# A change to a kernel

A Trainium2 kernel in raw Bass. Each change is traced through the code before it is run; then its result is given, and at the end why.

## The inputs

From the reference program:

~~~python
D_MODEL = 2048
BATCH = 1
SEQ = 1024
DEPTH = 1
HEAD_DIM = 64
MIX_WIDTH = D_MODEL
A_WIDTH = 3 * MIX_WIDTH // 8
A_HEADS = A_WIDTH // HEAD_DIM
DILATED_BRANCHES = ((128, 1), (512, 4), (2048, 16))
BAND_BLOCK = 128
B_WIDTH = MIX_WIDTH // 4
B_HEADS = B_WIDTH // HEAD_DIM
FOX_BLOCK = 128
C_VWIDTH = MIX_WIDTH - A_WIDTH - B_WIDTH
C_HEADS = 4
C_DV = C_VWIDTH // C_HEADS
C_DK = C_DV // 2
C_KWIDTH = C_HEADS * C_DK
GATE_RANK = 16
GATE_TEMP = 16.0
GLA_CHUNK = 64
RMS_EPS = 1e-6
IN_SPLITS = (A_WIDTH, A_WIDTH, A_WIDTH, A_WIDTH,
             B_WIDTH, B_WIDTH, B_WIDTH, B_WIDTH, B_HEADS,
             C_KWIDTH, C_KWIDTH, C_VWIDTH, C_VWIDTH, GATE_RANK)
IN_WIDTH = int(sum(IN_SPLITS))
SPLIT_IDX = [int(i) for i in np.cumsum(IN_SPLITS)[:-1]]
kernel_name = "hymba_style_dilated_fox_gla_hybrid"
_drawn_inputs = setup_inputs
def setup_inputs(seed: int = 0) -> dict:
    key = jax.random.key(seed)
    ks = jax.random.split(key, 13)
    nrm = jax.random.normal
    f32 = jnp.float32
    x = nrm(ks[0], (BATCH, SEQ, D_MODEL), f32)
    norm_g = 1.0 + 0.02 * nrm(ks[1], (DEPTH, D_MODEL), f32)
    w_in = nrm(ks[2], (DEPTH, D_MODEL, IN_WIDTH), f32) * D_MODEL ** -0.5
    a_q_gain = 1.0 + 0.02 * nrm(ks[3], (DEPTH, HEAD_DIM), f32)
    a_k_gain = 1.0 + 0.02 * nrm(ks[4], (DEPTH, HEAD_DIM), f32)
    b_q_gain = 1.0 + 0.02 * nrm(ks[5], (DEPTH, HEAD_DIM), f32)
    b_k_gain = 1.0 + 0.02 * nrm(ks[6], (DEPTH, HEAD_DIM), f32)
    fox_bias = (jnp.linspace(0.0, 6.0, B_HEADS, dtype=f32)[None, :]
                + 0.1 * nrm(ks[7], (DEPTH, B_HEADS), f32))
    gla_gate_up = nrm(ks[8], (DEPTH, GATE_RANK, C_KWIDTH), f32) * GATE_RANK ** -0.5
    gla_gate_bias = 0.1 * nrm(ks[9], (DEPTH, C_KWIDTH), f32)
    gla_out_gain = 1.0 + 0.02 * nrm(ks[10], (DEPTH, C_DV), f32)
    w_out = nrm(ks[11], (DEPTH, MIX_WIDTH, D_MODEL), f32) * MIX_WIDTH ** -0.5
    return {"x": x, "norm_g": norm_g, "w_in": w_in, "a_q_gain": a_q_gain,
            "a_k_gain": a_k_gain, "b_q_gain": b_q_gain, "b_k_gain": b_k_gain,
            "fox_bias": fox_bias, "gla_gate_up": gla_gate_up, "gla_gate_bias": gla_gate_bias,
            "gla_out_gain": gla_out_gain, "w_out": w_out}
def setup_inputs(seed=0):
    import zlib
    import numpy as np
    out = dict(_drawn_inputs(seed))
    spreads = {}
    factors = {'norm_g': 3.716,
     'a_q_gain': 8.0,
     'a_k_gain': 8.0,
     'b_q_gain': 8.0,
     'b_k_gain': 8.0,
     'gla_gate_bias': 3.785,
     'gla_out_gain': 8.0}
    for name, (base, spread) in spreads.items():
        noise = np.random.default_rng([zlib.crc32(name.encode()), seed]).standard_normal(out[name].shape)
        drawn = base * np.exp(spread * noise) if base else spread * noise
        out[name] = __import__('jax').numpy.asarray(drawn.astype(out[name].dtype))
    for name, factor in factors.items():
        out[name] = (out[name] * factor).astype(out[name].dtype)
    return out
~~~

## The kernel

This version passes the check below. Parts that the changes do not touch are left out, as marked.

~~~python
import concourse.bass as bass
from concourse import mybir
from contextlib import ExitStack
P = 128
SEQ = 1024
D_MODEL = 2048
KT = D_MODEL // P
NT = SEQ // P
HALF = 512
HEAD = 64
A_WIDTH = 768
B_WIDTH = 512
# ... lines 13 to 19 left out
A_PAIRS = A_WIDTH // P
B_PAIRS = B_WIDTH // P
# ... lines 22 to 32 left out
HALF_JOBS = 4
AHEAD = HALF_JOBS // 2
# ... lines 35 to 37 left out
PAIR_GROUPS = 4
# ... lines 39 to 44 left out
S_LOOP_B = S_B0 + PAIR_GROUPS
S_LAST_Z = S_LOOP_B + PAIR_GROUPS * (B_PAIRS - 1)
GROUPS = S_LAST_Z + 1
PAIRS = A_PAIRS + B_PAIRS
LAST = PAIRS - 1
Q_OUT = 4 * (GROUPS + AHEAD)
# ... lines 51 to 64 left out
GATE_HI, GATE_LO, GATE_HI_AGAIN, GATE_ROWS = 0, 32, 64, 64 + RANK
GATE_COLS = SEQ + C_K
SLOTS = 8 * PAIR_GROUPS
SLOT_SCORE = [1, 3, 4, 6, 8, 10, 11, 13, 16, 18, 19, 21, 23, 25, 27, 28]
SLOT_SCALE = [s + 1 for s in SLOT_SCORE]
SLOT_TURN = [s + 2 for s in SLOT_SCORE]
SLOT_PRODUCT = [min(s + 2, after) for s, after in zip(SLOT_TURN, SLOT_TURN[1:] + [SLOTS])]
SLOT_VALUES, SLOT_STACK1, SLOT_BOUND, SLOT_GATE, SLOT_SILU, SLOT_GATED = (0, 1), 2, 4, 5, 7, 8
VALUES_OF_FIRST = (3, 4)
LAST_BOUND, LAST_GATE, LAST_SILU = 15, 16, 18
SLOT_SQUARE = (14, 16, 20, 22)
SLOT_ROOT = (18, 24)
SLOT_STACK0 = 26
# ... lines 78 to 87 stand in the diff
    out += [("turn", j) for j in range(ITEMS) if SLOT_TURN[j] == slot]
    out += [("scale", j) for j in range(ITEMS) if SLOT_SCALE[j] == slot]
    out += [("score", j) for j in range(ITEMS) if SLOT_SCORE[j] == slot]
    out += [("stack1", 0)] * (slot == SLOT_STACK1) + [("bound", 0)] * (slot == SLOT_BOUND)
    out += [("gate", 0)] * (slot == SLOT_GATE) + [("silu", 0)] * (slot == SLOT_SILU)
    out += [("gated", 0)] * (slot == SLOT_GATED)
    if last_pair(pair):
        out += [("last bound", 0)] * (slot == LAST_BOUND) + [("last gate", 0)] * (slot == LAST_GATE)
        out += [("last silu", 0)] * (slot == LAST_SILU)
    out += [("sum", m) for m in range(4) if SLOT_SQUARE[m] + 1 == slot]
    out += [("root", i) for i in range(2) if SLOT_ROOT[i] == slot]
    out += [("square", m) for m in range(4) if SLOT_SQUARE[m] == slot]
    out += [("stack0", 0)] * (slot == SLOT_STACK0)
# ... lines 101 to 115 left out
def early_at(slot):
    return [n for n in range(EARLY) if EARLY_SLOT[n] == slot]
def first_pair(pair):
    return isinstance(pair, int) and pair == 0
def last_pair(pair):
    return isinstance(pair, int) and pair == LAST
# ... lines 122 to 125 left out
def build(nc, x, norm_g, w_in, a_q_gain, a_k_gain, b_q_gain, b_k_gain, fox_bias,
# ... lines 127 to 132 left out
    mixed = nc.dram_tensor("mixed_scratch", (D_MODEL, SEQ), F32, kind="Internal").ap()
# ... lines 134 to 136 left out
    with ExitStack() as ctx:
        def sb(name, shape, dt=F32, scope=ctx):
            return scope.enter_context(nc.sbuf_tensor(name, shape, dt))
        def sem(name):
            return ctx.enter_context(nc.semaphore(name))
# ... lines 142 to 150 left out
        act_hi = sb("act_hi", [P, KT, SEQ], F32R)
        act_lo = sb("act_lo", [P, KT, SEQ], F32R)
# ... lines 153 to 219 left out
        raw = sb("raw", [P, 2, SEQ], scope=pairs)
# ... lines 221 to 227 left out
        vz = sb("vz", [P, SEQ], scope=pairs)
        q_st = sb("q_st", [P, 2, SEQ], F32R, scope=pairs)
        gates = ExitStack()
        last_gate = sb("last_gate", [P, SEQ], scope=gates)
        gates.close()
        k_hi = sb("k_hi", [P, 2, SEQ], F32R, scope=pairs)
        k_lo = sb("k_lo", [P, 2, SEQ], F32R, scope=pairs)
        v_st = sb("v_st", [P, 2, NT, P], F32R, scope=pairs)
        prob = sb("prob", [P, 2, SEQ], scope=pairs)
        pt_hi = sb("pt_hi", [P, SEQ], F32R, scope=pairs)
        pt_lo = sb("pt_lo", [P, SEQ], F32R, scope=pairs)
        o_full = sb("o_full", [P, SEQ], scope=pairs)
        pairs.close()
        sq_wide = sq[:, :, :].rearrange("p a b -> p (a b)")
        last = ExitStack()
        _held = sb("held", [P, 2, SEQ], scope=last)
# ... lines 244 to 249 stand in the diff
            sem(n) for n in "consts levels_ready eps_ready gains_in small_in g_in rounded_consts".split())
        x_squared, x_logged, x_rooted, x_normed, x_turned, x_hi_done, x_lo_done = (
            sem(n) for n in "x_squared x_logged x_rooted x_normed x_turned x_hi_done x_lo_done".split())
        dist_chain, ws_hi_done, ws_lo_done, small_done, small_out, small_saved, lf_step, c_done = (
            sem(n) for n in "dist_chain ws_hi_done ws_lo_done small_done small_out small_saved lf_step c_done".split())
        c_saved, k_zeroed = sem("c_saved"), sem("k_zeroed")
        hi_done, lo_done, quarter_done, half_done, evac_done = (
            sem(n) for n in "hi_done lo_done quarter_done half_done evac_done".split())
        q_in, k_in, v_in, z_in, sq_done, sq_lo_done, ssq_done = (
            sem(n) for n in "q_in k_in v_in z_in sq_done sq_lo_done ssq_done ".split())
        normed, qh_done, ql_done, kh_done, k_other_done, kl_done, v_turned, vh_done = (
            sem(n) for n in "normed qh_done ql_done kh_done k_other_done kl_done v_turned vh_done".split())
        vl_done, z_bounded, gate_chain, sigmoid_done, silu_done, ssq_logged, root_done = (
            sem(n) for n in "vl_done z_bounded gate_chain sigmoid_done silu_done ssq_logged root_done".split())
        s_done, masked, exp_done, recip_done, prob_done, t_done, pth_done, ptl_done = (
            sem(n) for n in "s_done masked exp_done recip_done prob_done t_done pth_done ptl_done".split())
        pv_done, o_moved, o_summed, o_done, mixed_saved = (
            sem(n) for n in "pv_done o_moved o_summed o_done mixed_saved".split())
        gla_rank_in, gla_up_in, gla_bias_in, gla_q_in, gla_k_in, gla_v_in, gla_z_in, gla_saved = (
            sem(n) for n in "gla_rank_in gla_up_in gla_bias_in gla_q_in gla_k_in gla_v_in gla_z_in gla_saved".split())
        gla_gate, gla_sum, gla_abs, gla_exp, gla_log, gla_min, gla_a, gla_scan = (
            sem(n) for n in "gla_gate gla_sum gla_abs gla_exp gla_log gla_min gla_a gla_scan".split())
        gla_scaled = sem("gla_scaled")
        gate_zeroed, gate_in, gate_rounded, gate_lows, gate_saved = (
            sem(n) for n in "gate_zeroed gate_in gate_rounded gate_lows gate_saved".split())
        gla_diag, gla_zero, gla_diff, gla_decay, gla_ql, gla_kl, gla_lv, gla_put = (
            sem(n) for n in "gla_diag gla_zero gla_diff gla_decay gla_ql gla_kl gla_lv gla_put".split())
        gla_vt, gla_vcopy, gla_eb, gla_qe, gla_ldiff, gla_le, gla_ke, gla_kt = (
            sem(n) for n in "gla_vt gla_vcopy gla_eb gla_qe gla_ldiff gla_le gla_ke gla_kt".split())
        gla_kcopy, gla_ds, gla_state = (
            sem(n) for n in "gla_kcopy gla_ds gla_state".split())
        gla_o, gla_ocopy, gla_osq, gla_ln, gla_rstd, gla_norm, gla_ot, gla_ez = (
            sem(n) for n in "gla_o gla_ocopy gla_osq gla_ln gla_rstd gla_norm gla_ot gla_ez".split())
        gla_zb, gla_sigmoid, gla_silu, gla_out = (
            sem(n) for n in "gla_zb gla_sigmoid gla_silu gla_out".split())
        mix_hi, mix_lo, out_ready, out_summed, partial_ready, partial_summed = (
            sem(n) for n in "mix_hi mix_lo out_ready out_summed partial_ready partial_summed".split())
        bias_in = [sem("bias_landed0"), sem("bias_landed1")]
        w_in_sem = [sem("w_landed0"), sem("w_landed1")]
# ... lines 289 to 295 stand in the diff
        @block.sync
        def _(sp):
            def load_quarter(s, kq, col):
                sp.wait_ge(lo_done, 4 * (s + AHEAD) + kq - 1)
                load_weights(kq, col)
            def load_weights(kq, col):
                sp.dma_start(w_raw[:, kq % 2, :].rearrange("p (k c) -> p k c", k=4),
                             w_in_k[:, 4 * kq:4 * kq + 4, bass.ds(col, P)]).then_inc(w_in_sem[kq % 2], 16)
            def load_rows(dst, row, n, name):
                sp.dma_start(dst, proj[bass.ds(row, n), :]).then_inc(name, 16)
            def saved(s):
                for th in range(2):
                    sp.wait_ge(proj_saved[th], 16 * (s + 1))
            def load_x(t):
# ... lines 310 to 353 left out
            with sp.Fori(AHEAD, C_ALONE) as s:
                for kq in range(4):
                    load_quarter(s, kq, COL_CQ + s * P)
            def store_head(c):
                sp.wait_ge(gla_out, 2 * (c + 1))
                sp.dma_start(mixed[bass.ds(A_WIDTH + B_WIDTH + c * C_DV, C_DV), :].rearrange("(h p) t -> p h t", p=C_DK),
# ... lines 360 to 409 left out
            def load_gate(pair, row):
                saved(S_LAST_Z if last_pair(pair) else S_LOOP_A + PAIR_GROUPS * pair + 3)
                load_rows(vz[:], row, P, z_in)
            def load_q(pair, base, row):
                sp.wait_ge(qh_done, 2 * pair)
                sp.wait_ge(ql_done, 2 * pair)
                saved_of(pair, 0)
                load_rows(raw[:, 0, :], base + row, P, q_in)
            def load_k(pair, base, stride, row):
                sp.wait_ge(kh_done, 2 * pair)
                sp.wait_ge(k_other_done, 2 * pair)
                sp.wait_ge(kl_done, 2 * pair)
                saved_of(pair, 1)
                load_rows(raw[:, 1, :], base + stride + row, P, k_in)
            def load_values(pair, base, stride, row):
                if not (isinstance(pair, int) and pair < 2):
                    sp.wait_ge(mixed_saved, 16 * (pair - 1))
                saved_of(pair, 2)
                sp.wait_ge(normed, 2 * (pair + 1))
                load_rows(sq_wide, base + 2 * stride + row, P, v_in)
                if base == COL_B:
                    sp.wait_ge(masked, ITEMS * (pair - 1) + NT)
                    load_bias(pair, 0)
            def load_bias(pair, h):
# ... lines 434 to 440 stand in the diff
                    for kq in kqs:
                        load_quarter(group + g, kq, columns[g])
                first = first_pair(pair)
                weights(0, range(2 if first else 0, 3))
                if fox:
                    sp.wait_ge(masked, ITEMS * pair)
                    load_bias(pair, 1)
                if first:
                    load_values(0, 0, A_WIDTH, 0)
                else:
                    load_gate(pair - 1, gate_row)
                weights(0, (3,))
                weights(1, range(3))
                if not first:
                    store_pair(pair - 1)
# ... lines 456 to 462 left out
            def load_out_rows(n, kk, col):
                sp.wait_ge(lo_done, Q_OUT + n - 1)
                slot = (EARLY + kk) % 2 if not isinstance(n, int) else n % 2
                sp.dma_start(w_raw[:, slot, :], w_out_k[:, OUT_ORDER[kk], bass.ds(col, HALF)])\
                    .then_inc(w_in_sem[slot], 16)
            def load_out_quarter(cg, kk):
                load_out_rows(EARLY + KT * (cg - 1) + kk, kk, cg * HALF)
# ... lines 470 to 474 left out
            load_k(0, 0, A_WIDTH, 0)
            for kq in range(2, 4):
                load_quarter(S_FIRST_V, kq, 2 * A_WIDTH)
            for kq in range(2):
                load_quarter(S_LOOP_A, kq, P)
            pair_loads(0, S_LOOP_A, columns_of(0, A_WIDTH, P, 0, A_WIDTH, 0), False, (0, P), A_WIDTH, None)
            with sp.Fori(1, A_PAIRS - 1) as p:
                pair_loads(p, S_LOOP_A + 4 * p, columns_of(0, A_WIDTH, (p + 1) * P, 0, A_WIDTH, p * P), False,
                           (0, (p + 1) * P), A_WIDTH, 3 * A_WIDTH + (p - 1) * P)
            pair_loads(A_PAIRS - 1, S_B0, columns_of(COL_B, B_WIDTH, 0, 0, A_WIDTH, (A_PAIRS - 1) * P), False,
                       (COL_B, 0), B_WIDTH, 3 * A_WIDTH + (A_PAIRS - 2) * P)
            pair_loads(A_PAIRS, S_LOOP_B, columns_of(COL_B, B_WIDTH, P, COL_B, B_WIDTH, 0), True,
                       (COL_B, P), B_WIDTH, 3 * A_WIDTH + (A_PAIRS - 1) * P)
# ... lines 488 to 498 stand in the diff
                sp.dma_start(early_stage(t), x_rows[t * P:(t + 1) * P, 0:HALF]).then_inc(res_in[t], 16)
            def store_partial(t):
                sp.wait_ge(partial_summed, t + 1)
                sp.dma_start(partial[t * P:(t + 1) * P, :], early_stage(t)).then_inc(out_saved[t], 16)
            last_column = COL_B + 3 * B_WIDTH + (B_PAIRS - 1) * P
            for kq in range(3):
                load_quarter(S_LAST_Z, kq, last_column)
            load_gate(LAST - 1, last_column - P)
# ... lines 507 to 531 stand in the diff
                for r, tiles in enumerate(ROUNDS[:-1]):
                    if n == (KT - 1) * (r + 1) + 3:
                        for t in tiles:
                            store_partial(t)
                        for t in ROUNDS[r + 1]:
                            if t >= 4:
                                load_early_residual(t)
            def load_res(cg):
                for t in range(NT):
                    sp.wait_ge(out_saved[t], 16 * cg)
                    sp.dma_start(res[:, t, :], x_rows[t * P:(t + 1) * P, bass.ds(cg * HALF, HALF)])\
                        .then_inc(res_in[t], 16)
            def save_out(cg, t):
                only = isinstance(cg, int) and cg == OUT_CG
                col, src = (0, res_first) if only else (cg * HALF, res)
                sp.wait_ge(out_summed, NT * (cg - 1) + t + 1)
                sp.dma_start(out_rows[t * P:(t + 1) * P, bass.ds(col, HALF)], src[:, t, :]).then_inc(out_saved[t], 16)
            for kk in range(3):
# ... lines 550 to 562 stand in the diff
            with sp.Fori(2, OUT_CG) as cg:
                for kk in range(2):
                    load_out_quarter(cg, kk)
                for t in range(NT):
                    save_out(cg - 1, t)
                for kk in range(2, 6):
                    load_out_quarter(cg, kk)
                load_res(cg)
                for kk in range(6, KT):
                    load_out_quarter(cg, kk)
            load_out_rows(EARLY + KT * (OUT_CG - 1), KT - 1, 0)
            for t in range(NT):
                sp.dma_start(res_first[:, t, :], partial[t * P:(t + 1) * P, :]).then_inc(res_in[t], 16)
            for t in range(NT):
# ... lines 577 to 582 left out
        def _(pool):
# ... lines 584 to 645 left out
            def low_parts(pair, h):
# ... lines 647 to 649 left out
                pool.wait_ge(qh_done, 2 * pair + h + 1)
                pool.tensor_tensor(q_st[other, h, :], raw[own, 0, :], q_st[own, h, :].bitcast(F32),
                                   ALU.subtract).then_inc(ql_done, 1)
                pool.wait_ge(kh_done, 2 * pair + h + 1)
                pool.tensor_tensor(k_lo[own, h, :], raw[own, 1, :], k_hi[own, h, :].bitcast(F32),
                                   ALU.subtract).then_inc(kl_done, 1)
# ... lines 656 to 664 left out
        def _(act):
            def split_hi(s, kq):
                slot = kq % 2
                if kq == 1:
                    act.wait_ge(half_done, 2 * s)
                if kq >= 2:
                    act.wait_ge(quarter_done, 3 * (s + AHEAD) + kq - 1)
                act.wait_ge(w_in_sem[slot], 16 * (2 * (s + AHEAD) + kq // 2 + 1))
                act.activation(w_hi[:, slot, :], w_raw[:, slot, :], ACT.Copy).then_inc(hi_done, 1)
            def split_hi_half(n, kq):
                slot = kq % 2
                if kq == 1 and n > 0:
                    act.wait_ge(half_done, n)
                if kq >= 2:
                    act.wait_ge(quarter_done, 3 * n + kq - 1)
                act.wait_ge(w_in_sem[slot], 16 * (2 * n + kq // 2 + 1))
                act.activation(w_hi[:, slot, :], w_raw[:, slot, :], ACT.Copy).then_inc(hi_done, 1)
            def split_hi_out(cg, kk):
                slot = (EARLY + kk) % 2
# ... lines 684 to 688 left out
                else:
                    act.wait_ge(quarter_done, 3 * (GROUPS + AHEAD) + EARLY - len(ROUNDS) + (KT - 1) * (cg - 1) + kk - 1 + (kk == 0))
                act.wait_ge(w_in_sem[slot], 16 * (2 * (GROUPS + AHEAD) + (KT // 2) * (cg - 1) + (EARLY + kk) // 2 + 1))
                act.activation(w_hi[:, slot, :], w_raw[:, slot, :], ACT.Copy).then_inc(hi_done, 1)
            def split_hi_early(n):
                r, kk = (n - 2) // (KT - 1), (n - 2) % (KT - 1)
                if n == 1:
                    act.wait_ge(half_done, 2 * GROUPS)
                elif kk == KT - 2:
                    act.wait_ge(partial_ready, ROUNDS[r][-1] + 1)
                else:
                    act.wait_ge(quarter_done, 3 * (GROUPS + AHEAD) + (KT - 2) * r + kk + 1)
                act.wait_ge(w_in_sem[n % 2], 16 * (2 * (GROUPS + AHEAD) + n // 2 + 1))
                act.activation(w_hi[:, n % 2, :], w_raw[:, n % 2, :], ACT.Copy).then_inc(hi_done, 1)
            def evac(s, th):
                act.wait_ge(half_done, 2 * s + th + 1)
                act.wait_ge(proj_saved[th], 16 * s)
                act.activation(stage[:, th, :], bank[th][:], ACT.Copy).then_inc(evac_done, 1)
# ... lines 707 to 731 left out
            def turned_hi(t):
                for b in range(4):
                    act.wait_ge(x_turned, 4 * t + b + 1)
                    act.activation(act_hi[:, 4 * b:4 * b + 4, t * P:(t + 1) * P],
                                   turn_banks[b].rearrange("p (k t) -> p k t", k=4), ACT.Copy).then_inc(x_hi_done, 1)
            def evac_half(n):
                act.wait_ge(half_done, n + 1)
                if n >= 2:
                    act.wait_ge(proj_saved[n % 2], 16 * (n // 2))
                act.activation(stage[:, n % 2, :], bank[n % 2][:], ACT.Copy).then_inc(evac_done, 1)
# ... lines 742 to 768 left out
            act.activation(ws_st[:, :, 0:SMALL], ws_raw[:, :, :], ACT.Copy).then_inc(ws_hi_done, 1)
# ... lines 770 to 773 left out
            act.activation(ident_r[:], ident[:], ACT.Copy).then_inc(rounded_consts, 1)
            act.activation(causal_r[:], causal[:], ACT.Copy).then_inc(rounded_consts, 1)
            act.activation(half_ones_r[:], half_ones[:], ACT.Copy).then_inc(rounded_consts, 1)
            act.wait_ge(small_done, 1)
            act.activation(small[:], scores[SMALL_LO:STACK, :], ACT.Copy).then_inc(small_moved, 1)
# ... lines 779 to 796 left out
            act.activation(gate_split.bitcast(F32R), gate_raw, ACT.Copy).then_inc(gate_rounded, 1)
            with act.Fori(AHEAD, C_ALONE) as s:
                group(s, COL_CQ + s * P, lambda slot: None)
            def gla_steps(c, slot):
# ... lines 801 to 814 left out
                if slot == G_TURN_V:
                    for i in range(4):
                        act.wait_ge(gla_vt, 4 * c + i + 1)
                        act.activation(v_rows[:, 2 * i:2 * i + 2, :],
                                       banks[2 + i][:, 0:2 * C_DV].rearrange("p (t v) -> p t v", t=2), ACT.Copy)\
# ... lines 820 to 825 left out
                if slot == G_TURN_K:
                    for i in range(2):
                        act.wait_ge(gla_kt, 2 * c + i + 1)
                        act.activation(k_rows[:, 4 * i:4 * i + 4, :],
                                       banks[6 + i][:, 0:4 * C_DK].rearrange("p (t d) -> p t d", t=4), ACT.Copy)\
# ... lines 831 to 838 left out
                if slot == G_OUT:
                    for i in range(4):
                        act.wait_ge(gla_o, 4 * c + i + 1)
                        act.activation(o_rows[:, 2 * i:2 * i + 2, :],
                                       banks[2 + i][:, 0:2 * C_DV].rearrange("p (t v) -> p t v", t=2), ACT.Copy)\
# ... lines 844 to 861 left out
            def square(pair, m):
                if m % 2 == 0:
                    act.wait_ge((q_in, k_in)[m // 2], 16 * (pair + 1))
                if m < 2 and not (isinstance(pair, int) and pair < 2):
                    act.wait_ge(silu_done, pair - 1)
                    act.wait_ge(mixed_saved, 16 * (pair - 1))
# ... lines 868 to 871 left out
                src = raw[:, m // 2, (m % 2) * HALF:(m % 2 + 1) * HALF]
# ... lines 873 to 881 left out
            def stack(pair, h):
# ... lines 883 to 886 left out
                act.activation(q_st[own, h, :], raw[own, 0, :], ACT.Copy).then_inc(qh_done, 1)
                act.activation(k_hi[own, h, :], raw[own, 1, :], ACT.Copy).then_inc(kh_done, 1)
            def values(pair, b):
                act.wait_ge(pv_done, ITEMS * pair)
                act.wait_ge(v_turned, 2 * pair + b + 1)
                act.activation(v_st[:, :, 4 * b:4 * b + 4, 0:HEAD],
                               side[:].rearrange("p (t h c) -> p h t c", t=4, h=2), ACT.Copy).then_inc(vh_done, 1)
            def gate(pair):
                to = last_gate[:] if last_pair(pair) else sq_wide
# ... lines 896 to 906 left out
            def turn(pair, j):
# ... lines 908 to 910 left out
                act.activation(pt_hi[:, 0:n], turned[:, 0:n], ACT.Copy).then_inc(pth_done, 1)
            def product(pair, j):
                if j % 4 == 3:
# ... lines 914 to 916 left out
                    if u == 0 and not first_pair(pair):
                        act.wait_ge(o_done, pair)
                    act.wait_ge(pv_done, ITEMS * pair + j + 1)
                    act.activation(o_full[own, cols], pv[other, :], ACT.Copy).then_inc(o_moved, 1)
            def steps_at(pair, slot, has_next=True):
                for name, j in steps_of(pair, slot):
                    if name == "values":
                        values(pair, j)
                    elif name == "product":
                        product(pair, j)
                    elif name == "turn":
                        turn(pair, j)
                    elif name == "score":
                        score(pair, j)
                    elif name == "stack1":
                        stack(pair, 1)
                    elif name == "gate" and not first_pair(pair):
                        gate(pair - 1)
                    elif name == "last gate":
                        gate(LAST)
                    elif name == "square" and has_next:
                        square(pair + 1, j)
                    elif name == "sum" and has_next:
                        log_sum(pair + 1, j)
                    elif name == "root" and has_next:
                        root(pair + 1, j)
                    elif name == "stack0" and has_next:
                        stack(pair + 1, 0)
            def first_steps(slot):
                for name, j in first_steps_of(slot):
                    if name == "sum":
                        log_sum(0, j)
                    elif name == "root":
                        root(0, j)
                    elif name == "square":
                        square(0, j)
                    elif name == "stack0":
# ... lines 954 to 959 left out
            def last_body():
                def steps(slot):
                    steps_at(LAST, slot, False)
                    for kk in range(KT - 1):
                        if MIX_SLOT[kk] == slot:
                            mix_hi_part(kk)
                group(S_LAST_Z, COL_B + 3 * B_WIDTH + (B_PAIRS - 1) * P, steps)
                for slot in range(8, SLOTS + 1):
                    last_pair_slot(slot, lambda: steps(slot))
            def last_pair_slot(slot, steps):
                ahead = [n + 1 for n in early_at(slot)]
                for n in ahead[:1]:
                    split_next(n)
                steps()
                for n in ahead[1:]:
                    split_next(n)
            def split_next(n):
                if n < EARLY:
                    split_hi_early(n)
# ... lines 979 to 991 stand in the diff
            pair_body(A_PAIRS - 1, S_B0, columns_of(COL_B, B_WIDTH, 0, 0, A_WIDTH, (A_PAIRS - 1) * P))
            with act.Fori(0, B_PAIRS - 1) as p:
                pair_body(A_PAIRS + p, S_LOOP_B + 4 * p, columns_of(COL_B, B_WIDTH, (p + 1) * P, COL_B, B_WIDTH, p * P))
# ... lines 995 to 1001 stand in the diff
                    split_hi_out(*((cg, kk + 1) if kk < KT - 1 else (cg + 1, 0)))
        @block.vector
        def _(dve):
            def split_lo(s, kq):
                slot = kq % 2
                dve.wait_ge(hi_done, 4 * (s + AHEAD) + kq + 1)
                dve.tensor_tensor(w_lo[:, slot, :], w_raw[:, slot, :], w_hi[:, slot, :].bitcast(F32), ALU.subtract)\
                    .then_inc(lo_done, 1)
            def group(s, steps):
                for slot in range(8):
                    if slot % 2 == 0:
                        split_lo(s, slot // 2 + 1)
                    steps(slot)
            def split_lo_half(n, kq):
                dve.wait_ge(hi_done, 4 * n + kq + 1)
                dve.tensor_tensor(w_lo[:, kq % 2, :], w_raw[:, kq % 2, :], w_hi[:, kq % 2, :].bitcast(F32), ALU.subtract)\
# ... lines 1018 to 1025 left out
            def turned_lo(t):
                for b in range(4):
                    dve.wait_ge(x_hi_done, 4 * t + b + 1)
                    at = (slice(None), slice(4 * b, 4 * b + 4), slice(t * P, (t + 1) * P))
                    dve.tensor_tensor(act_lo[at], turn_banks[b].rearrange("p (k t) -> p k t", k=4),
                                      act_hi[at].bitcast(F32), ALU.subtract).then_inc(x_lo_done, 1)
# ... lines 1032 to 1053 left out
            dve.tensor_tensor(ws_st[:, :, SMALL_LO:STACK], ws_raw[:, :, :], ws_st[:, :, 0:SMALL].bitcast(F32),
                              ALU.subtract).then_inc(ws_lo_done, 1)
# ... lines 1056 to 1082 left out
            def forget(slot):
# ... lines 1084 to 1086 left out
                if slot == 4:
                    dve.wait_ge(lf_step, 4)
                    dve.scalar_tensor_tensor(out=lf_min, in0=lf_min, scalar=0.0, in1=lf_abs, op0=ALU.min,
                                             op1=ALU.subtract).then_inc(lf_step, 1)
# ... lines 1091 to 1102 left out
            for rows, cols in ((slice(GATE_HI_AGAIN, GATE_ROWS), slice(0, SEQ)),
                               (slice(GATE_LO, GATE_LO + RANK), slice(SEQ, GATE_COLS))):
                dve.tensor_tensor(gate_split[rows, cols].bitcast(F32R), gate_raw[rows, cols], gate_split[rows, cols],
                                  ALU.subtract).then_inc(gate_lows, 1)
            with dve.Fori(AHEAD, C_ALONE) as s:
# ... lines 1108 to 1112 left out
            def gla_steps(c, slot):
# ... lines 1114 to 1131 left out
                for l in range(LEVELS):
                    if slot == G_LEVEL[l]:
# ... lines 1134 to 1139 left out
                        dve.tensor_tensor(ev[:, :, 1, :], bv[:, :, 1, :], edge, ALU.subtract).then_inc(gla_diff, 1)
                        dve.tensor_tensor(ev[:, :, 0, :], edge, bv[:, :, 0, :], ALU.subtract).then_inc(gla_diff, 1)
# ... lines 1142 to 1149 left out
                if slot == G_CARRY - 1:
                    dve.wait_ge(gla_kl, LEVELS * (c + 1) - 1)
                    bt = g_b[:].rearrange("p (t q) -> p t q", t=NT)
                    dve.tensor_tensor(g_t[:, 1, :].rearrange("p (t q) -> p t q", t=NT),
                                          bt[:, :, P - 1:P].broadcast_to([C_DK, NT, P]), bt, ALU.subtract)\
# ... lines 1155 to 1202 left out
            def square(pair, m):
                dve.wait_ge(sq_done, 2 * (4 * pair + m + 1))
                dve.tensor_tensor(sq_lo[:, m % 2, :], sq[:, m % 2, :], sq_hi[:].bitcast(F32),
                                  ALU.subtract).then_inc(sq_lo_done, 1)
            def norm(pair, i, kind):
                dve.wait_ge(root_done, 2 * pair + i + 1)
                dve.scalar_tensor_tensor(out=raw[:, i, :], in0=raw[:, i, :], scalar=gains[:, 2 * kind + i:2 * kind + i + 1],
                                         in1=sq_wide, op0=ALU.mult, op1=ALU.mult).then_inc(normed, 1)
            def stack(pair, h):
# ... lines 1212 to 1215 left out
                dve.tensor_copy(k_hi[other, h, :], raw[own, 1, :]).then_inc(k_other_done, 1)
            def values(pair, b):
                dve.wait_ge(vh_done, 2 * pair + b + 1)
                at = v_st[:, :, 4 * b:4 * b + 4, :]
                dve.tensor_tensor(at[:, :, :, HEAD:P], side[:].rearrange("p (t h c) -> p h t c", t=4, h=2),
                                  at[:, :, :, 0:HEAD].bitcast(F32), ALU.subtract).then_inc(vl_done, 1)
            def bound(pair):
                dve.wait_ge(z_in, 16 * (pair + 1))
                if last_pair(pair):
                    dve.wait_ge(s_done, ITEMS * pair + NT)
                    dve.tensor_scalar(last_gate[:], vz[:], LOWEST, None, ALU.max).then_inc(z_bounded, 1)
                else:
                    dve.wait_ge(v_turned, 2 * (pair + 2))
                    dve.tensor_scalar(sq_wide, vz[:], LOWEST, None, ALU.max).then_inc(z_bounded, 1)
            def silu(pair):
                dve.wait_ge(sigmoid_done, pair + 1)
                dve.tensor_tensor(vz[:], vz[:], last_gate[:] if last_pair(pair) else sq_wide, ALU.mult).then_inc(silu_done, 1)
            def gated(pair, rows, cols, halves):
                dve.wait_ge(silu_done, pair + 1)
                dve.wait_ge(o_summed, 4 * pair + halves)
                dve.tensor_tensor(vz[rows, cols], o_full[rows, cols], vz[rows, cols], ALU.mult).then_inc(o_done, 1)
# ... lines 1237 to 1258 left out
            def turn(pair, j):
                n = (j % NT + 1) * P
                dve.wait_ge(pth_done, ITEMS * pair + j + 1)
                dve.tensor_tensor(pt_lo[:, 0:n], turned[:, 0:n], pt_hi[:, 0:n].bitcast(F32), ALU.subtract)\
                    .then_inc(ptl_done, 1)
            def product(pair, j):
                if j % 4 == 3:
# ... lines 1266 to 1269 left out
                    if last_pair(pair) and h == 1:
                        gated(pair, own, cols, u + 1)
            def steps_at(pair, kind, slot, next_kind):
                for name, j in steps_of(pair, slot):
                    if name == "values":
                        values(pair, j)
                    elif name == "product":
                        product(pair, j)
                    elif name == "turn":
                        turn(pair, j)
                    elif name == "scale":
                        scale(pair, j)
                    elif name == "score":
                        score(pair, j, kind)
                    elif name == "stack1":
                        stack(pair, 1)
                    elif name == "bound" and not first_pair(pair):
                        bound(pair - 1)
                    elif name == "silu" and not first_pair(pair):
                        silu(pair - 1)
                    elif name == "gated" and not first_pair(pair):
                        gated(pair - 1, slice(0, P), slice(0, SEQ), 4)
                    elif name == "last bound":
                        bound(LAST)
                    elif name == "last silu":
                        silu(LAST)
                        gated(LAST, slice(0, HEAD), slice(0, SEQ), 2)
                    elif name == "root" and next_kind is not None:
                        norm(pair + 1, j, next_kind)
                    elif name == "square" and next_kind is not None:
                        square(pair + 1, j)
                    elif name == "stack0" and next_kind is not None:
                        stack(pair + 1, 0)
            def first_steps(slot):
                for name, j in first_steps_of(slot):
                    if name == "root":
                        norm(0, j, 0)
                    elif name == "square":
                        square(0, j)
                    elif name == "stack0":
# ... lines 1310 to 1315 left out
            def last_body():
                def steps(slot):
                    steps_at(LAST, 1, slot, None)
                    for kk in range(KT - 1):
                        if MIX_SLOT[kk] == slot:
                            mix_lo_part(kk)
                group(S_LAST_Z, steps)
# ... lines 1323 to 1331 left out
            def split_next(n):
                if n % (KT - 1) == 0 and n > 0:
                    early_sums(n // (KT - 1) - 1)
                split_lo_out(n + 1)
            def split_lo_out(n):
                slot = n % 2
                dve.wait_ge(hi_done, Q_OUT + n + 1)
                dve.tensor_tensor(w_lo[:, slot, :], w_raw[:, slot, :], w_hi[:, slot, :].bitcast(F32),
                                  ALU.subtract).then_inc(lo_done, 1)
            def early_sums(r):
                for i, t in enumerate(ROUNDS[r]):
                    dve.wait_ge(res_in[t], 16)
                    dve.wait_ge(partial_ready, t + 1)
                    dve.tensor_tensor(early_stage(t), early_banks[i], early_stage(t), ALU.add)\
# ... lines 1346 to 1353 stand in the diff
            pair_body(A_PAIRS - 1, 0, S_B0, 1)
            with dve.Fori(0, B_PAIRS - 1) as p:
                pair_body(A_PAIRS + p, 1, S_LOOP_B + 4 * p, 1)
            last_body()
            early_sums(len(ROUNDS) - 1)
            def add_residual(cg):
                for t in range(NT):
                    dve.wait_ge(res_in[t], 16 * (cg + 1))
                    dve.wait_ge(out_ready, NT * (cg - 1) + t + 1)
                    to = (res_first if isinstance(cg, int) and cg == OUT_CG else res)[:, t, :]
                    dve.tensor_tensor(to, banks[t], to, ALU.add).then_inc(out_summed, 1)
            def split_lo_group(cg, kk):
                slot = (EARLY + kk) % 2
                dve.wait_ge(hi_done, Q_OUT + EARLY + KT * (cg - 1) + kk + 1)
                dve.tensor_tensor(w_lo[:, slot, :], w_raw[:, slot, :], w_hi[:, slot, :].bitcast(F32),
# ... lines 1369 to 1375 stand in the diff
                for kk in range(KT):
                    split_lo_group(*((cg, kk + 1) if kk < KT - 1 else (cg + 1, 0)))
                add_residual(cg)
            add_residual(OUT_CG)
        @block.tensor
        def _(pe):
            def half_quarter(s, kq, th):
                if th == 0:
                    pe.wait_ge(lo_done, 4 * (s + AHEAD) + kq + 1)
                if kq == 0:
                    pe.wait_ge(evac_done, 2 * s + th - 1)
                mm = quarter(bank[th][:], kq, th)
                if kq == 3:
                    mm.then_inc(half_done, 1)
                elif th == 1:
                    mm.then_inc(quarter_done, 1)
            def quarter(acc, kq, th):
                at = slice(th * HALF, (th + 1) * HALF)
                for k in range(4):
                    hi, lo = (w[:, kq % 2, k * P:(k + 1) * P] for w in (w_hi, w_lo))
                    xh, xl = (a[:, 4 * kq + k, at] for a in (act_hi, act_lo))
# ... lines 1397 to 1401 left out
            def half_job(n, kq):
# ... lines 1403 to 1407 left out
                quarter(bank[n % 2][:], kq, n // 2).then_inc(half_done if kq == 3 else quarter_done, 1)
# ... lines 1409 to 1413 left out
            def small_columns(th):
# ... lines 1415 to 1417 left out
                for k in range(KT):
                    pe.matmul(scores[0:STACK, at], ws_st[:, k, :], act_hi[:, k, at], start=(k == 0), stop=False)
                    mm = pe.matmul(scores[0:STACK, at], ws_st[:, k, :], act_lo[:, k, at], start=False, stop=(k == KT - 1))
# ... lines 1421 to 1446 left out
            with pe.Fori(AHEAD, C_ALONE) as s:
# ... lines 1448 to 1544 left out
            def score(pair, j, kind):
                h, i = j // NT, j % NT
                n = (i + 1) * P
                if i == 0:
                    pe.wait_ge(ql_done, 2 * pair + h + 1)
                    pe.wait_ge(kl_done, 2 * pair + h + 1)
                    pe.wait_ge(k_other_done, 2 * pair + h + 1)
# ... lines 1552 to 1583 left out
            def steps_at(pair, kind, slot, has_next):
                for name, j in steps_of(pair, slot):
                    if name == "values":
                        values(pair, j)
                    elif name == "product":
                        product(pair, j)
                    elif name == "turn":
                        turn(pair, j)
                    elif name == "score":
                        score(pair, j, kind)
                    elif name == "sum" and has_next:
# ... lines 1595 to 1599 left out
            def last_body():
                group(S_LAST_Z, lambda slot: steps_at(LAST, 1, slot, False))
                for slot in range(8, SLOTS + 1):
                    steps_at(LAST, 1, slot, False)
                    for n in early_at(slot):
                        early_quarter(n)
            def early_quarter(n):
                r, kk = n // (KT - 1), n % (KT - 1)
                k = OUT_ORDER[kk]
                pe.wait_ge(lo_done, Q_OUT + n + 1)
                pe.wait_ge(mix_lo, kk + 1)
                for i, t in enumerate(ROUNDS[r]):
                    if kk == 0:
                        pe.wait_ge(evac_done, 2 * GROUPS)
                        pe.wait_ge(vl_done, 2 * PAIRS)
                        if r > 0:
                            pe.wait_ge(partial_summed, ROUNDS[r - 1][i] + 1)
                    hi, lo = (a[:, k, t * P:(t + 1) * P] for a in (act_hi, act_lo))
# ... lines 1618 to 1622 left out
                if kk < KT - 2:
                    mm.then_inc(quarter_done, 1)
# ... lines 1625 to 1636 left out
            def out_quarter(cg, kk, only=False):
                at_end = kk == KT - 1
                slot = EARLY % 2 if only else (EARLY + kk) % 2
                k = OUT_ORDER[kk]
                pe.wait_ge(lo_done, Q_OUT + EARLY + KT * (cg - 1) + (0 if only else kk) + 1)
                if at_end:
                    pe.wait_ge(mix_lo, KT)
                for t in range(NT):
                    if kk == 0 and isinstance(cg, int):
                        pe.wait_ge(o_summed, 4 * PAIRS)
                        pe.wait_ge(partial_summed, NT)
                    elif kk == 0 or only:
                        pe.wait_ge(out_summed, NT * (cg - 2) + t + 1)
                    hi, lo = (a[:, k, t * P:(t + 1) * P] for a in (act_hi, act_lo))
# ... lines 1651 to 1655 left out
                if not at_end:
                    mm.then_inc(quarter_done, 1)
# ... lines 1658 to 1680 left out
~~~

## The check

Each version is built for the chip and then run in the instruction-level simulator with its race detector on. The run must end, and the outputs must be finite and agree with the reference within bounds. A version can fail by a data race, a semaphore race, a deadlock, NaN or inf, wrong values, a read of memory that it has not written, or a refusal by the build. The simulator fills memory that was never written with NaN and refuses most reads of bytes that still belong to an earlier tile.

## Change 1, to the kernel above

~~~diff
--- before.py
+++ after.py
@@ -78,10 +78,12 @@
 FIRST_SQUARE, FIRST_ROOT, FIRST_STACK0 = (1, 2, 4, 5), (3, 6), 7
 ROUNDS = ((0, 1, 2), (3, 4, 5), (6, 7))
 EARLY = len(ROUNDS) * (KT - 1)
-EARLY_SLOT = [8 + n if n < KT - 1 else 23 + (n - KT + 1) // 3 for n in range(EARLY)]
-MIX_SLOT = [6 + (kk * 6) // 5 for kk in range(KT - 1)]
-MIX_AFTER = [max(0, (kk * 12 - 14) // 10) for kk in range(KT - 1)]
-OUT_ORDER = [k for k in range(KT) if k not in (LAST - 1, LAST)] + [LAST - 1, LAST]
+EARLY_SLOT = [8 + (n * 5) // 9 for n in range(EARLY)]
+MIX_SLOT = [4, 4, 5, 6, 6, 7, 8, 9, 9, 10, 10, 11, 12, 12, 13]
+OUT_ORDER = list(range(LAST - 1)) + [LAST + 1, LAST + 2, LAST - 1] + list(range(LAST + 3, KT)) + [LAST]
+KK_GATED = OUT_ORDER.index(LAST - 1)
+MIX_LOADS = [k for k in range(0, KT, 2) if k != LAST - 1]
+MIX_BUFS = 4
 def steps_of(pair, slot):
     out = [("values", b) for b in range(2) if (VALUES_OF_FIRST if first_pair(pair) else SLOT_VALUES)[b] == slot]
     out += [("product", j) for j in range(ITEMS) if SLOT_PRODUCT[j] == slot]
@@ -244,6 +246,8 @@
         res = sb("res", [P, NT, HALF], scope=last)
         res_first = sb("res_first", [P, NT, HALF], scope=last)
         last.close()
+        def mix_row(k):
+            return vz[:] if k in (LAST - 1, LAST) else act_lo[:, k, :].bitcast(F32)
         def early_stage(t):
             return (stage, sq)[t // 2 % 2][:, t % 2, :]
         consts, levels_ready, eps_ready, gains_in, small_in, g_in, rounded_consts = (
@@ -289,7 +293,7 @@
         x_in = [sem(f"x_landed{b}") for b in range(X_BUFS)]
         ws_zeroed, small_moved = sem("ws_zeroed"), sem("small_moved")
         proj_saved = [sem("proj_saved0"), sem("proj_saved1")]
-        mix_in = [sem("mix_landed0"), sem("mix_landed1")]
+        mix_in = [sem(f"mix_landed{i}") for i in range(MIX_BUFS)]
         res_in = [sem(f"res_landed{t}") for t in range(NT)]
         out_saved = [sem(f"out_saved{t}") for t in range(NT)]
         block = ctx.enter_context(nc.Block())
@@ -434,7 +438,7 @@
                 sp.dma_start(logit_bias[:, h, :], decay[bass.ds(2 * (pair - A_PAIRS) + h, 1), :]
                              .broadcast_to([P, SEQ])).then_inc(bias_in[h], 16)
             def store_pair(pair):
-                sp.wait_ge(o_done, LAST + 3 if last_pair(pair) else pair + 1)
+                sp.wait_ge(o_done, pair + 1)
                 sp.dma_start(mixed[bass.ds(pair * P, P), :], vz[:]).then_inc(mixed_saved, 16)
             def pair_loads(pair, group, columns, fox, next_base, next_stride, gate_row):
                 def weights(g, kqs):
@@ -488,11 +492,16 @@
             with sp.Fori(1, B_PAIRS - 1) as p:
                 pair_loads(A_PAIRS + p, S_LOOP_B + 4 * p, columns_of(COL_B, B_WIDTH, (p + 1) * P, COL_B, B_WIDTH, p * P), True,
                            (COL_B, (p + 1) * P), B_WIDTH, COL_B + 3 * B_WIDTH + (p - 1) * P)
-            def load_mixed(kk):
-                if kk >= 2:
-                    sp.wait_ge(mix_lo, kk - 1)
-                sp.dma_start(raw[:, kk % 2, :], mixed[OUT_ORDER[kk] * P:(OUT_ORDER[kk] + 1) * P, :])\
-                    .then_inc(mix_in[kk % 2], 16)
+            def load_mixed(i):
+                k = MIX_LOADS[i]
+                if i >= MIX_BUFS:
+                    sp.wait_ge(mix_hi, 2 * (i - MIX_BUFS) + 2)
+                if k < 12:
+                    sp.wait_ge(quarter_done, 3 * (S_LAST_Z + AHEAD) + k // 4 + 1)
+                else:
+                    sp.wait_ge(half_done, 2 * GROUPS)
+                sp.dma_start(act_lo[:, k:k + 2, :].bitcast(F32), mixed[k * P:(k + 2) * P, :].rearrange("(k p) t -> p k t", p=P))\
+                    .then_inc(mix_in[i % MIX_BUFS], 16)
             def load_early_residual(t):
                 if t >= 4:
                     sp.wait_ge(out_saved[t - 4], 16)
@@ -507,25 +516,23 @@
             sp.wait_ge(masked, ITEMS * LAST)
             load_bias(LAST, 1)
             load_quarter(S_LAST_Z, 3, last_column)
-            for split in (ql_done, qh_done, kh_done, k_other_done, kl_done):
-                sp.wait_ge(split, 2 * PAIRS)
             sp.wait_ge(gla_saved, 16 * C_HEADS)
+            sp.wait_ge(mixed_saved, 16 * (LAST - 1))
             load_mixed(0)
             load_mixed(1)
-            for n in range(2):
-                load_out_rows(n, n, 0)
+            load_out_rows(0, 0, 0)
             load_mixed(2)
+            load_mixed(3)
+            load_out_rows(1, 1, 0)
+            load_mixed(4)
+            load_mixed(5)
+            load_mixed(6)
             for n in range(2, EARLY):
-                if n == 3:
-                    store_pair(LAST - 1)
                 load_out_rows(n, n % (KT - 1), 0)
-                if n == 5:
-                    sp.wait_ge(mixed_saved, 16 * LAST)
+                if n == 6:
+                    sp.wait_ge(mix_lo, KK_GATED + 1)
                     load_gate(LAST, last_column)
-                for kk in range(3, KT - 1):
-                    if MIX_AFTER[kk] == n:
-                        load_mixed(kk)
-                if n == 6:
+                if n == 7:
                     sp.wait_ge(silu_done, LAST)
                     for t in range(4):
                         load_early_residual(t)
@@ -550,13 +557,11 @@
                 load_out_quarter(1, kk)
             for t in ROUNDS[-1]:
                 store_partial(t)
-            store_pair(LAST)
-            sp.wait_ge(mixed_saved, 16 * PAIRS)
-            load_mixed(KT - 1)
             for t in range(NT):
                 sp.wait_ge(out_saved[t], 16)
             for kk in range(3, 6):
                 load_out_quarter(1, kk)
+            sp.wait_ge(mix_lo, KT)
             load_res(1)
             for kk in range(6, KT):
                 load_out_quarter(1, kk)
@@ -979,13 +984,16 @@
                 else:
                     split_hi_out(1, 0)
             def mix_hi_part(kk):
-                act.wait_ge(mix_in[kk % 2], 16 * (kk // 2 + 1))
-                kq = OUT_ORDER[kk] // 4
-                if kq < 3:
-                    act.wait_ge(quarter_done, 3 * (S_LAST_Z + AHEAD) + kq + 1)
+                k = OUT_ORDER[kk]
+                if k == LAST - 1:
+                    act.wait_ge(o_done, LAST)
+                    act.wait_ge(quarter_done, 3 * (S_LAST_Z + AHEAD) + k // 4 + 1)
+                elif k == LAST:
+                    act.wait_ge(o_done, LAST + 3)
                 else:
-                    act.wait_ge(half_done, 2 * GROUPS)
-                act.activation(act_hi[:, OUT_ORDER[kk], :], raw[:, kk % 2, :], ACT.Copy).then_inc(mix_hi, 1)
+                    i = MIX_LOADS.index(k // 2 * 2)
+                    act.wait_ge(mix_in[i % MIX_BUFS], 16 * (i // MIX_BUFS + 1))
+                act.activation(act_hi[:, k, :], mix_row(k), ACT.Copy).then_inc(mix_hi, 1)
             pair_body(0, S_LOOP_A, columns_of(0, A_WIDTH, P, 0, A_WIDTH, 0))
             with act.Fori(1, A_PAIRS - 1) as p:
                 pair_body(p, S_LOOP_A + 4 * p, columns_of(0, A_WIDTH, (p + 1) * P, 0, A_WIDTH, p * P))
@@ -995,7 +1003,7 @@
             last_body()
             for kk in range(KT):
                 split_hi_out(*((1, kk + 1) if kk < KT - 1 else (2, 0)))
-                if kk == 6:
+                if kk == 2:
                     mix_hi_part(KT - 1)
             with act.Fori(2, OUT_CG) as cg:
                 for kk in range(KT):
@@ -1346,8 +1354,9 @@
                         .then_inc(partial_summed, 1)
             def mix_lo_part(kk):
                 dve.wait_ge(mix_hi, kk + 1)
-                dve.tensor_tensor(act_lo[:, OUT_ORDER[kk], :], raw[:, kk % 2, :],
-                                      act_hi[:, OUT_ORDER[kk], :].bitcast(F32), ALU.subtract).then_inc(mix_lo, 1)
+                k = OUT_ORDER[kk]
+                dve.tensor_tensor(act_lo[:, k, :], mix_row(k), act_hi[:, k, :].bitcast(F32), ALU.subtract)\
+                    .then_inc(mix_lo, 1)
             pair_body(0, 0, S_LOOP_A, 0)
             with dve.Fori(1, A_PAIRS - 1) as p:
                 pair_body(p, 0, S_LOOP_A + 4 * p, 0)
@@ -1369,7 +1378,7 @@
                                   ALU.subtract).then_inc(lo_done, 1)
             for kk in range(KT):
                 split_lo_group(*((1, kk + 1) if kk < KT - 1 else (2, 0)))
-                if kk == 6:
+                if kk == 2:
                     mix_lo_part(KT - 1)
             add_residual(1)
             with dve.Fori(2, OUT_CG) as cg:
~~~

### Trace

1. Diff, hunk by hunk.
- Constants: `EARLY_SLOT`, `MIX_SLOT`, `OUT_ORDER` change; `KK_GATED`, `MIX_LOADS`, `MIX_BUFS` are new.
- `mix_row(k)`: `vz` for k 8 and 9, otherwise `act_lo[:, k, :]` viewed as F32.
- `mix_in`: four semaphores.
- `store_pair`: the LAST case is dropped.
- `load_mixed`: two rows of `mixed` per DMA into `act_lo`, with new waits.
- SP tail: split waits and `store_pair(LAST - 1)` go; `load_gate(LAST)` waits for `mix_lo`.
- SP output part: `store_pair(LAST)`, its `mixed_saved` wait and the last `load_mixed` go; a `mix_lo` wait precedes `load_res(1)`.
- ACT `mix_hi_part`: new waits and source; its last call moves to kk 2.
- DVE `mix_lo_part`: source `mix_row`; the last call moves to kk 2.

2. Constants. `A_PAIRS` = 6, `B_PAIRS` = 4, `LAST` = 9. `OUT_ORDER` = 0..7, 10, 11, 8, 12..15, 9: sixteen entries, each row once. `KK_GATED` = 10. `MIX_LOADS` = [0, 2, 4, 6, 10, 12, 14]. `MIX_SLOT` has 15 entries, as `range(KT - 1)` needs. `EARLY_SLOT` puts n 0,1 in slot 8; 2,3 in 9; 4,5 in 10; 6,7 in 11; 8 in 12; 9,10 in 13; 13,14 in 15; 15,16 in 16; and n = 44 in 8 + 24 = 32. `range(8, SLOTS + 1)` reaches 32, so no quarter is lost.

3. Does the DMA overwrite `act_lo` while the last projection reads it? Half jobs give 12 increments of `quarter_done`, and groups from s = 2 give 3 each, so group s starts at 3 * (s + 2). The wait `3 * (S_LAST_Z + AHEAD) + k // 4 + 1` is met by the th = 1 matmul of quarter k // 4. Rows k and k + 1 lie in one quarter because k is even. k = 0, 2 need the first increment, 4, 6 the second, 10 the third; 12 and 14 wait for `half_done` 2 * GROUPS. The Trainium skill has matmuls completing in program order. The overwrite is ordered.

4. Does `act_hi` keep that protection? For loaded rows, ACT waits on `mix_in`, whose DMA was issued after the quarter. Row 8 has its own `quarter_done` wait, third increment. Row 9 belongs to the same quarter and comes later on ACT. DVE writes `act_lo[:, k, :]` only after `mix_hi`, so rows 8 and 9 are covered there too.

5. Is the data in `mixed` present? Stored pairs are 0..7: `pair_loads(8)` calls `store_pair(7)`. `sp.wait_ge(mixed_saved, 16 * (LAST - 1))` is 128, all eight. GLA rows 10..15 start at 1280 = `A_WIDTH + B_WIDTH`; `gla_saved` 16 * C_HEADS covers them. Rows 8 and 9 are never loaded, so the removed stores leave no reader in the printed code.

6. `mix_in` reuse. i = 4 shares semaphore 0 with i = 0. SP waits for `mix_hi` >= 2, and both kk 0 and 1 have then met their wait of 16. i = 5 waits for 4 (kk 2, 3, load 1); i = 6 waits for 6 (kk 4, 5, load 2). ACT's second value is 16 * (4 // 4 + 1) = 32. kk 8 and 9 are k 10 and 11, both i = 4. No two DMAs fill the same count, the hazard the Trainium skill's DMA page warns of.

7. In-place subtraction. DVE writes `act_lo[:, k, :]` from the same bytes minus `act_hi`. ACT's read is finished, since DVE waits for `mix_hi` kk + 1, and that also implies the DMA landed. Each element is read at the address it is written to, and fp32 `tensor_tensor` has no two-port mode. Both inputs start at partition 0. Arithmetic matches the former source.

8. Does SP form a cycle in the last group? `load_mixed(0)`, `(1)` need PE slot 1. `load_out_rows(0)` needs lo of quarter 2, DVE slot 2. Loads 2 and 3 need PE slot 3. `load_out_rows(1)` needs `Q_OUT`, DVE slot 4. Load 4 needs PE slot 5 and `mix_hi` 2. Load 5 needs PE slot 7 and `mix_hi` 4, ACT slot 6; load 6 needs `mix_hi` 6, ACT slot 7. ACT through slot 7 uses kk 0..5, loads 0..2, and weight piece 0: all issued earlier. ACT slot 8's kk 6 uses load 3, also issued. SP then reaches piece 2, wanted at the end of ACT slot 8. No cycle.

9. Two early quarters per slot. ACT slot 8 splits piece 1, runs steps, then piece 2, which waits for PE early quarter 0. That quarter needs piece 0's lo and `mix_lo` 1, both from before slot 8. PE's quarter 1 needs piece 1's lo, whose hi came first. At slot 16, ACT's hi 16 waits for `partial_ready` 3 from n = 14; `early_sums(0)` at n = 15 needs the same and the residuals. Hi 17 waits for PE's n = 15, which waits for those sums. The chain runs forward. DVE's slot loop is left out; earlier code already put three pieces into a slot.

10. Are mixed rows ready for PE? n = 10 in slot 13 needs `mix_lo` 11, made in slot 10; n = 14 in slot 15 needs 15, made in slot 13.

11. Row 8 from `vz`. ACT waits for `o_done` 9. DVE's `gated(8)` at slot 8 is the ninth increment, before `MIX_SLOT[10]` = 10. SP after piece 6 waits for `mix_lo` 11, then `load_gate(LAST)` overwrites `vz`: both readers are finished. Does that wait starve slot 10? Slot 10 uses pieces 5 and 6, both issued; piece 7 belongs to slot 11. `bound(LAST)` at slot 15 then finds `z_in`.

12. Early residuals go to `stage` and `sq` at n = 7. `silu_done` 9 closes the read of `sq_wide`, and `saved(S_LAST_Z)` inside the preceding `load_gate` closes `stage`. Rounds 1 and 2 reload at n = 18 and 33, before sums at n = 30 and the end.

13. Row 9. `o_done` reaches 9 + 1 (head 0) + 2 (head 1) = 12 = LAST + 3 in the last body. ACT and DVE take it after splitting piece kk = 3 of column group 1. SP has issued kk 0..5 before `sp.wait_ge(mix_lo, KT)`; kk = 5 needs lo through kk = 3, made just before `mix_lo_part(15)`. PE needs row 9 only at kk = 15. No cycle.

14. `res` may overlap `vz`, because `held` reserves only the 8 KiB equal to `raw`. `load_res(1)` now follows `mix_lo` 16, after both reads of `vz`. That same chain, through `o_done` 12, finishes the attention reads the removed `mixed_saved` wait used to imply.

15. Removed split waits guarded `raw`; nothing in the change writes `raw` any longer. They go with their purpose.

16. Operand legality. `act_lo[...].bitcast(F32)` against F32 DRAM is no cast, so SP may issue it. The destination's dim 0 is the partition and `(k p) t -> p k t` is on the DRAM side. Would a builder rule about unrounded writes into an F32R tensor object? Matmuls read those bytes only after DVE rewrites them as F32R; the Trainium skill does not say more. This stays open as a small risk. SBUF allocation is unchanged and three semaphores net two more.

17. Weighing. No fault was found. The riskiest new access is the DMA into `act_lo` under the running projection, closed by the `quarter_done` / `half_done` waits in `load_mixed`; second is `vz` reuse, closed by `sp.wait_ge(mix_lo, KK_GATED + 1)` and `sp.wait_ge(mix_lo, KT)`. The forecast is a pass, with left-out DVE slot code and the F32R view as residual doubt.

Verdict before the run: it passes the check (chance of passing: 84 in 100).

### Result

The version passed the check. It also gave the right result on a Trainium2 chip.

## Why change 1 passed

A near version failed with a data race:

~~~text
RaceCondition: Single-core race (core 0)
WRITE(res) without proper synchronization with prior op READ(vz) which is DVE instruction #1534, but this WRITE is only synchronized with DVE instructions through #1533. The current op is SDMA packets on HWDGE queue of SP (qSPDynamicHW) engines 0,1,2,3,4,5,6,7,8,9,10,11,12,13,14,15 (#434 on engine 0).
Prior Instruction I-6734 : DVE TensorTensor wait:S[mix_hi]>=16 out=[dt.float32r@act_lo_set+9216:[[16384, 128], [1, 1024]]] in=[dt.float32@vz_set:[[1024, 128], [1, 1024]], dt.float32@act_hi_set+9216:[[16384, 128], [1, 1024]]] op=AluOpType.subtract  update:S[mix_lo]++1
[cut]
~~~

From that version to this one:

~~~diff
--- before.py
+++ after.py
@@ -562,4 +562,5 @@
             for kk in range(3, 6):
                 load_out_quarter(1, kk)
+            sp.wait_ge(mix_lo, KT)
             load_res(1)
             for kk in range(6, KT):
~~~

The delicate place is the reuse of `vz`. Row 9 is no longer loaded into `raw`: `mix_row` returns `vz[:]`, and ACT and then DVE read it only after splitting piece kk = 3 of the first output column group. `load_res(1)` writes `res`, which the near version's message shows sharing bytes with `vz`. The rule, from the message, is that this DMA must be ordered after the last read of those bytes.

Without the added line, SP's last semaphore wait on DVE comes from `load_out_quarter(1, 5)`, which needs `lo_done` only through kk = 3. DVE issues that split, likely #1533, immediately before `mix_lo_part(KT - 1)`. The message names #1534: it waits for `mix_hi` >= 16, writes `act_lo_set+9216` (row 9, 9 * 1024) and reads `vz_set`. The write of `res` was synchronised only through #1533.

`sp.wait_ge(mix_lo, KT)` closes it: the sixteenth increment is carried by #1534 itself and, through `mix_hi`, follows ACT's read. It causes no cycle, since SP has already issued pieces 0 to 5 and DVE needs only piece 3.

The early DMAs into `act_lo` are held by the `quarter_done` and `half_done` waits, and the reload of `vz` by `sp.wait_ge(mix_lo, KK_GATED + 1)`. In the kernel before the change, `sp.wait_ge(mixed_saved, 16 * PAIRS)` stood before `load_res(1)` and covered `vz`.

The trace in hindsight. The forecast was right. Steps 13 and 14 decided it: they placed `mix_lo_part(15)` directly after the kk = 3 split and let only `mix_lo` 16 protect `vz` from `res`.

Step 16 is wrong in the word "three" of "three semaphores net two more": `mix_in` goes from two semaphores to `MIX_BUFS` = 4, so the net of two more is right. The verdict did not rest on it.

Step 14's overlap of `res` and `vz` rested on allocations partly left out; the near version's message confirms it. Step 9 rested on a left-out DVE slot loop; the pass shows no deadlock there. The open doubt of step 16, a DMA writing an F32 view of `act_lo`, is settled by the accepted build and the right result on the chip.

To carry over. When a change makes an engine read a source buffer directly instead of through a stored and reloaded copy, check that every later DMA into bytes shared with that buffer waits for the last such read, not for the instruction just before it on that engine.
